# A change to a kernel

A Trainium2 kernel in raw Bass. Each change is traced through the code before it is run; then its result is given, and at the end why.

## The inputs

From the reference program:

~~~python
D_MODEL = 2048
BATCH = 1
SEQ = 256
DEPTH = 1
CHUNK = 64
SSM_EXPAND = 2
D_INNER = SSM_EXPAND * D_MODEL
SSM_HEAD_DIM = 64
SSM_HEADS = D_INNER // SSM_HEAD_DIM
SSM_GROUPS = 8
SSM_STATE = 128
CONV_K = 4
CONV_DIM = D_INNER + 2 * SSM_GROUPS * SSM_STATE
ATT_HEAD_DIM = 64
ATT_HEADS = D_MODEL // ATT_HEAD_DIM
ATT_KV_HEADS = 8
WINDOW = 128
WINDOW_CHUNKS = WINDOW // CHUNK
REL_BUCKETS = 32
REL_MAX_DIST = 128
D_FF = 4 * D_MODEL
EPS = 1e-6
Z_OFF = 0
XBC_OFF = Z_OFF + D_INNER
DT_OFF = XBC_OFF + CONV_DIM
Q_OFF = DT_OFF + SSM_HEADS
K_OFF = Q_OFF + ATT_HEADS * ATT_HEAD_DIM
V_OFF = K_OFF + ATT_KV_HEADS * ATT_HEAD_DIM
GA_OFF = V_OFF + ATT_KV_HEADS * ATT_HEAD_DIM
GB_OFF = GA_OFF + D_MODEL
IN_COLS = GB_OFF + D_MODEL
kernel_name = 'hybrid_ssd_swa_sink_encoder'
_drawn_inputs = setup_inputs
def setup_inputs(seed: int = 0) -> dict:
    key = jax.random.key(seed)
    ks = jax.random.split(key, 20)
    f32 = jnp.float32
    def nrm(k, shape, fan_in):
        return jax.random.normal(k, shape, f32) * (fan_in ** -0.5)
    x = jax.random.normal(ks[0], (BATCH, SEQ, D_MODEL), f32)
    rel_table = jax.random.normal(ks[1], (REL_BUCKETS, ATT_HEADS), f32) * 0.5
    norm1_w = 1.0 + 0.05 * jax.random.normal(ks[2], (DEPTH, D_MODEL), f32)
    w_in = nrm(ks[3], (DEPTH, D_MODEL, IN_COLS), D_MODEL)
    conv_w = nrm(ks[4], (DEPTH, CONV_K, CONV_DIM), CONV_K)
    conv_b = 0.02 * jax.random.normal(ks[5], (DEPTH, CONV_DIM), f32)
    dt0 = jnp.exp(jax.random.uniform(ks[6], (DEPTH, SSM_HEADS), f32,
                                     math.log(1e-3), math.log(1e-1)))
    dt_bias = dt0 + jnp.log(-jnp.expm1(-dt0))
    a_log = jnp.log(jax.random.uniform(ks[7], (DEPTH, SSM_HEADS), f32, 1.0, 16.0))
    d_skip = 1.0 + 0.05 * jax.random.normal(ks[8], (DEPTH, SSM_HEADS), f32)
    ssm_norm_w = 1.0 + 0.05 * jax.random.normal(ks[9], (DEPTH, D_INNER), f32)
    sinks = 0.5 * jax.random.normal(ks[10], (DEPTH, ATT_HEADS), f32)
    w_proj_ssm = nrm(ks[11], (DEPTH, D_INNER, D_MODEL), D_INNER)
    w_proj_attn = nrm(ks[12], (DEPTH, ATT_HEADS * ATT_HEAD_DIM, D_MODEL), ATT_HEADS * ATT_HEAD_DIM)
    w_out = nrm(ks[13], (DEPTH, D_MODEL, D_MODEL), D_MODEL)
    norm2_w = 1.0 + 0.05 * jax.random.normal(ks[14], (DEPTH, D_MODEL), f32)
    w_up = nrm(ks[15], (DEPTH, D_MODEL, D_FF), D_MODEL)
    w_down = nrm(ks[16], (DEPTH, D_FF, D_MODEL), D_FF)
    final_norm_w = 1.0 + 0.05 * jax.random.normal(ks[17], (D_MODEL,), f32)
    return {'x': x, 'rel_table': rel_table, 'norm1_w': norm1_w, 'w_in': w_in,
            'conv_w': conv_w, 'conv_b': conv_b, 'dt_bias': dt_bias, 'a_log': a_log,
            'd_skip': d_skip, 'ssm_norm_w': ssm_norm_w, 'sinks': sinks,
            'w_proj_ssm': w_proj_ssm, 'w_proj_attn': w_proj_attn, 'w_out': w_out,
            'norm2_w': norm2_w, 'w_up': w_up, 'w_down': w_down,
            'final_norm_w': final_norm_w}
def setup_inputs(seed=0):
    import zlib
    import numpy as np
    out = dict(_drawn_inputs(seed))
    spreads = {}
    factors = {'conv_b': 4.045, 'd_skip': 9.565, 'sinks': 8.0}
    for name, (base, spread) in spreads.items():
        noise = np.random.default_rng([zlib.crc32(name.encode()), seed]).standard_normal(out[name].shape)
        drawn = base * np.exp(spread * noise) if base else spread * noise
        out[name] = jnp.asarray(drawn.astype(out[name].dtype))
    for name, factor in factors.items():
        out[name] = (out[name] * factor).astype(out[name].dtype)
    return out
~~~

## The kernel

This version passes the check below. Parts that the changes do not touch are left out, as marked.

~~~python
from contextlib import ExitStack
import numpy as np
import concourse.bass as bass
from concourse import mybir
F32 = mybir.dt.float32
F32R = mybir.dt.float32r
ALU = mybir.AluOpType
ACT = mybir.ActivationFunctionType
AX = mybir.AxisListType
P = 128
T = 256
TB = T // P
D = 2048
DI = 4096
L = 64
NCH = T // L
SSM_H, SSM_G, NST = 64, 8, 128
HPG = SSM_H // SSM_G
# ... lines 19 to 34 left out
KT = D // P
KPU = 2
UPC = KT // KPU
# ... lines 38 to 42 left out
C_CONVB = C_CONVW + 4 * CONV_T
# ... lines 44 to 46 left out
C_SKIP = C_SSMN + DI // P
C_SINK = C_SKIP + DI // P
C_DTB = C_SINK + ATT_H
C_ALOG = C_DTB + 1
C_ALL = C_ALOG + 1
K_ID = 0
K_MASK = K_ID + P
SW = 3 * P
# ... lines 55 to 57 left out
class Lin:
# ... lines 59 to 67 left out
    def times(self, m):
        return Lin(self.c * m, [(k * m, r) for k, r in self.terms])
# ... lines 70 to 72 left out
    def val(self):
        v = self.c
        for k, r in self.terms:
            v = r * k + v
        return v
def at(base, step, i):
    return Lin(base + step * i) if isinstance(i, int) else Lin(base).along(step, i)
def cut_at_off(i, size, off):
    return slice(off + i * size, off + (i + 1) * size) if isinstance(i, int) else bass.ds(i * size + off, size)
def cut_at(i, size):
    return slice(i * size, (i + 1) * size) if isinstance(i, int) else bass.ds(i * size, size)
class Chunk:
    def __init__(self, unit, units, number):
        self.unit = unit
# ... lines 87 to 99 left out
U_MLP = U_OUT + 4 * UPC
HALF_U = 8 * UPC + 4 * 2 * UPC
# ... lines 102 to 107 left out
def x_chunk(g):
    return Chunk(at(U_X, 2 * UPC, g), UPC, at(N_X, 2, g))
def z_chunk(g):
    return Chunk(at(U_X + UPC, 2 * UPC, g), UPC, at(N_X + 1, 2, g))
# ... lines 112 to 127 left out
def up_chunk(half, j, pair=None):
    unit = Lin(U_MLP + j * UPC).along(HALF_U, half)
    number = Lin(N_MLP + j).along(HALF_N, half)
    if pair is not None:
        unit, number = unit.along(2 * UPC, pair), number.along(2, pair)
# ... lines 133 to 135 left out
def build(nc, x, w_in, w_ssm, w_att, w_out, w_up, w_down, rel_table, fnorm, cols_in, consts_in, onehot_in, out):
# ... lines 137 to 139 left out
    with ctx:
        def sb(name, shape, dt=F32, stack=ctx):
            return stack.enter_context(nc.sbuf_tensor(name, shape, dt))
        def sem(name):
            return ctx.enter_context(nc.semaphore(name))
# ... lines 145 to 149 left out
        cols = sb("cols", [P, C_ALL])
# ... lines 151 to 161 left out
        cbm = sb("cbm", [P, SSM_G, SW], stack=mix)
        dec = [sb(f"dec{n}", [P, 4, SW], stack=mix) for n in range(2)]
        xraw = sb("xraw", [P, 4, 3 + T], stack=mix)
        xc = sb("xc", [P, 4, T], stack=mix)
        x_fm = sb("x_fm", [P, 4, T], stack=mix)
        xdt = sb("xdt", [P, TB, CW], stack=mix)
        probs = sb("probs", [P, TB, CW], stack=mix)
        probsT = sb("probsT", [P, TB, CW], stack=mix)
        tmcols = sb("tmcols", [P, 4, SSM_H], stack=mix)
# ... lines 171 to 173 left out
        cb_g = sb("cb_g", [P, SW], stack=mix)
        smx = sb("smx", [P, 5, 8], stack=mix)
        mix.close()
        x_tm = y32[:, 0:16, :].rearrange("p (b j) t -> p b (j t)", b=TB)
        bc = y32[:, 0:16, :]
        dtw = y32[0:SSM_H, 16:32, :]
# ... lines 180 to 184 left out
        ms_g, rstd_g = sq[:, 2, :], sq[:, 3, :]
# ... lines 186 to 188 left out
        sga = sb("sga", [P, TB, CW], stack=mrg)
        sgb = sb("sgb", [P, TB, CW], stack=mrg)
        y_hi = sb("y_hi", [P, 32, T], F32R, stack=mrg)
        att_hi = sb("att_hi", [P, KT, T], F32R, stack=mrg)
        merged = sb("merged", [P, TB, D], stack=mrg)
        mrg.close()
        mlp = ExitStack()
        h_tm = sb("h_tm", [P, TB, D], stack=mlp)
        u2 = sb("u2", [P, TB, D], stack=mlp)
# ... lines 198 to 204 left out
        mp = ctx.enter_context(nc.psum_tensor("mp", [P, 4, 512], F32))
        loaded = [sem(f"loaded{n}") for n in range(RING)]
        hi_ready, lo_ready, unit_used = sem("hi_ready"), sem("lo_ready"), sem("unit_used")
        chunk_free = [sem(f"chunk_free{n}") for n in range(2)]
        x_loaded, small_loaded = sem("x_loaded"), sem("small_loaded")
        table_loaded = sem("table_loaded")
        ss_ready, stat_step, rstd_ready, xn_ready = sem("ss_ready"), sem("stat_step"), sem("rstd_ready"), sem("xn_ready")
        ln_ready, ln_step = sem("ln_ready"), sem("ln_step")
        tr_done, st_hi_done, st_lo_done = sem("tr_done"), sem("st_hi_done"), sem("st_lo_done")
        dt_step, dt_act, dt_ready = sem("dt_step"), sem("dt_act"), sem("dt_ready")
        dtT_done, tmcols_ready, rows_stored = sem("dtT_done"), sem("tmcols_ready"), sem("rows_stored")
        line_done, line_copied, skew_stored = sem("line_done"), sem("line_copied"), sem("skew_stored")
        pads_ready, kv_copied, kv_spread = sem("pads_ready"), sem("kv_copied"), sem("kv_spread")
# ... lines 218 to 224 stand in the diff
        pv_done, att_copied = sem("pv_done"), sem("att_copied")
# ... lines 226 to 232 stand in the diff
        relu_done, relu_sq, hT_hi_done, hT_lo_done = sem("relu_done"), sem("relu_sq"), sem("hT_hi_done"), sem("hT_lo_done")
        out_ready, stored = sem("out_ready"), sem("stored")
        def spread(ap, *dims):
            return bass.AP(ap.tensor, ap.offset, [list(ap.ap[0])] + [list(d) for d in dims])
        block = ctx.enter_context(nc.Block())
        @block.sync
        def _(sp):
            sp.dma_start(x_tm[:, 0, :], x[0:P, :]).then_inc(x_loaded, 16)
            sp.dma_start(x_tm[:, 1, :], x[P:T, :]).then_inc(x_loaded, 16)
            sp.dma_start(cols[:, :], cols_in).then_inc(small_loaded, 16)
            sp.dma_start(consts[:, :], consts_in).then_inc(small_loaded, 16)
            def unit(n, src):
# ... lines 245 to 248 left out
            def chunk(ch, w, col, row0=0):
                for u in range(ch.units):
# ... lines 251 to 253 left out
                    unit(ch.unit + u, src.rearrange("(k p) c -> p k c", p=P))
            for u in range(DT_UNITS):
                unit(Lin(u), w_in[u * (D // 2):(u + 1) * (D // 2), DT_OFF:DT_OFF + P].rearrange("(k p) c -> p k c", p=P))
# ... lines 257 to 262 left out
            chunk(x_chunk(0), w_in, XBC_OFF)
            with sp.Fori(0, SSM_G - 1) as g:
                chunk(z_chunk(g), w_in, g * CW + Z_OFF)
                chunk(next_x(g), w_in, g * CW + (XBC_OFF + CW))
            chunk(z_chunk(SSM_G - 1), w_in, Z_OFF + (SSM_G - 1) * CW)
# ... lines 268 to 284 left out
            for b in range(TB):
                sp.wait_ge(out_ready, b + 1)
                sp.dma_start(out[b * P:(b + 1) * P, :], u2[:, b, :]).then_inc(stored, 16)
            sp.wait_ge(stored, 16 * TB)
        @block.gpsimd
        def _(pool):
            pool.memset(kdup[:, :, 0:L], 0.0).then_inc(pads_ready, 1)
            pool.memset(v_win[0:L, 0, :], 0.0).then_inc(pads_ready, 1)
            pool.memset(xraw[:, :, 0:3], 0.0).then_inc(pads_ready, 1)
            def group_qkv(g):
                pool.tensor_copy(q_g[:, :, :], qatt[:, cut_at(g, 2), :]).then_inc(qkv_ready, 1)
                pool.tensor_copy(k_g[:, :], kdup[:, cut_at(g, 1), :].rearrange("p a t -> p (a t)")).then_inc(qkv_ready, 1)
                pool.tensor_copy(v_g[:, :, :], v_win[:, :, cut_at(g, HD)]).then_inc(qkv_ready, 1)
            def group(g):
                it = at(0, 1, g)
                pool.wait_ge(dec_exp, (it.times(2) + 1).val())
                pool.tensor_copy(cb_g[:, :], cbm[:, cut_at(g, 1), :].rearrange("p a t -> p (a t)")).then_inc(cb_step, 1)
                pool.wait_ge(cb_step, (it + 1).val())
                cb = spread(cb_g[:, :], (0, 4), (1, SW))
# ... lines 304 to 310 stand in the diff
                pool.tensor_tensor(sq[:, 0, :], sq[:, 0, :], sq[:, 1, :], ALU.add).then_inc(folded, 1)
            pool.wait_ge(chunk_free[1], q_chunk(3).left.val())
            pool.wait_ge(kv_spread, 64)
            group_qkv(0)
            pool.wait_ge(cbm_ready, SSM_G)
            with pool.Fori(0, SSM_G - 1) as g:
                group(g)
                pool.wait_ge(pv_done, g + 1)
                group_qkv(g + 1)
            group(SSM_G - 1)
        @block.scalar
        def _(act):
            def cut(n, count, hooks=None):
                for u in range(count):
                    for hook in (hooks or {}).get(u, ()):
                        hook()
                    m = n + u
                    slot = m.mod(RING)
                    act.wait_ge(loaded[slot], (m.over(RING) + 1).times(16).val())
                    if m.c >= RING:
                        act.wait_ge(unit_used, (m + (1 - RING)).val())
                    act.activation(w_hi[:, slot, :], raw[:, slot, :], ACT.Copy).then_inc(hi_ready, 1)
            def wait_full(ch):
                act.wait_ge(unit_used, ch.end.val())
            def cut_chunk(ch, hooks=None):
                cut(ch.unit, ch.units, hooks)
            def statistics(r, src):
                for b in range(TB):
# ... lines 339 to 341 left out
                act.activation(stat[:, 4:6], stat[:, 2:4], ACT.Ln).then_inc(ln_step, 1)
                act.wait_ge(ln_step, r + 1)
                act.activation(stat[:, 6:8], stat[:, 4:6], ACT.Exp, scale=-0.5).then_inc(ln_ready, 1)
            def u2_like(r):
                return (y32[:, 16:32, :].rearrange("p (b j) t -> p b (j t)", b=TB), u2, u2)[r]
            def stationary(r, wcol):
                for kp in range(KT // 2):
                    act.wait_ge(tr_done, 8 * r + kp + 1)
                    for j in range(2):
                        k = 2 * kp + j
                        src = mp[:, kp % 4, j * T:(j + 1) * T]
                        scale = 1.0 if wcol is None else cols[:, wcol + k:wcol + k + 1]
                        ins = act.activation(st_hi[:, k, :], src, ACT.Copy, scale=scale)
                        ins.then_inc(st_hi_done, 1)
# ... lines 356 to 361 left out
            cut(Lin(0), DT_UNITS)
            def bias_line():
                act.wait_ge(line_done, 1)
                act.activation(line_sb, mp[0:ATT_H, 3, 0:LINE], ACT.Copy).then_inc(line_copied, 1)
# ... lines 366 to 368 left out
            def dt_bias():
                act.wait_ge(unit_used, DT_UNITS)
                act.activation(dtw[:, 0, :], mp[0:SSM_H, 0, 0:T], ACT.Identity,
                               bias=cols[0:SSM_H, C_DTB:C_DTB + 1]).then_inc(dt_act, 1)
                act.activation(smx[0:SSM_H, 0, 0:1], cols[0:SSM_H, C_ALOG:C_ALOG + 1], ACT.Exp).then_inc(dt_act, 1)
            def dt_exp():
                act.wait_ge(dt_step, 2)
                act.activation(dtw[:, 2, :], dtw[:, 1, :], ACT.Exp).then_inc(dt_act, 1)
            def dt_ln():
                act.wait_ge(dt_step, 3)
                act.activation(dtw[:, 4, :], dtw[:, 3, :], ACT.Ln).then_inc(dt_act, 1)
            def store_rows():
                act.wait_ge(dt_ready, 1)
                rows = dtw[:, 10:13, :].rearrange("h a t -> h (a t)")
                for half in range(2):
                    act.dma_start(decay_rows[half], rows[:, half * SW:(half + 1) * SW]).then_inc(rows_stored, 16)
            def load_decays(g):
                for n in range(2):
                    for half in range(2):
                        first = g * HPG + 4 * n
                        src = decay_rows[half, first:first + 4] if isinstance(first, int) else decay_rows[half, bass.ds(first, 4)]
                        src = bass.AP(src.tensor, src.offset, [[0, L], [SW, 4], [1, SW]])
                        act.dma_start(dec[n][half * L:(half + 1) * L, :, :], src).then_inc(dec_loaded, 16)
# ... lines 392 to 414 left out
            def queries_out(j):
                ch = q_chunk(j)
                wait_full(ch)
                act.activation(qatt[:, 4 * j:4 * j + 4, :], banks(ch), ACT.Copy, scale=HD ** -0.5).then_inc(chunk_free[ch.bank], 1)
            def conv_in(ch):
                wait_full(ch)
                act.activation(xraw[:, :, 3:3 + T], banks(ch), ACT.Copy).then_inc(chunk_free[ch.bank], 1)
            def conv_silu(k, dst):
                act.wait_ge(conv_done, (k + 1).val())
                act.activation(dst, xc[:, :, :], ACT.Silu).then_inc(silu_done, 1)
# ... lines 425 to 427 left out
            for j in range(1, 4):
                cut_chunk(bc_chunk(j), {3: [lambda: conv_in(bc_chunk(j - 1))],
                                        6: [lambda: conv_silu(Lin(j - 1), bc[:, 4 * (j - 1):4 * j, :])]})
            cut_chunk(q_chunk(0), {3: [lambda: conv_in(bc_chunk(3))], 6: [lambda: conv_silu(Lin(3), bc[:, 12:16, :])]})
            for j in range(1, 4):
                cut_chunk(q_chunk(j), {3: [lambda: queries_out(j - 1)]})
            def first_loads():
                act.wait_ge(rows_stored, 32)
                load_decays(0)
                act.wait_ge(skew_stored, 16)
                load_bias(0)
            cut_chunk(x_chunk(0), {3: [lambda: queries_out(3)], 4: [first_loads]})
            def mixers(g, last):
# ... lines 441 to 448 stand in the diff
                    act.activation(probs[:, :, :], probs[:, :, :], ACT.Exp).then_inc(exped, 1)
                def probsT_out():
                    act.wait_ge(pT_done, (it + 1).val())
                    act.activation(probsT[:, :, :], mp[:, 0:2, :], ACT.Copy).then_inc(pT_copied, 1)
                def z_silu():
                    wait_full(z)
                    act.activation(zs[:, :, :], banks(z), ACT.Silu).then_inc(chunk_free[1], 1)
                def square():
                    act.wait_ge(gated, (it + 1).val())
                    act.activation(sq, y32[:, cut_at(g, 4), :], ACT.Square).then_inc(squared, 1)
                def att_out():
                    act.wait_ge(pv_done, (it + 1).val())
                    act.activation(qatt[:, cut_at(g, 2), :], mp[:, 0, :].rearrange("p (j t) -> p j t", j=2),
# ... lines 462 to 470 stand in the diff
                def next_decays():
# ... lines 472 to 482 stand in the diff
            mixers(SSM_G - 1, True)
            def gate(ch, dst):
                wait_full(ch)
                act.activation(dst, acc[ch.bank][:, :, :], ACT.Sigmoid).then_inc(chunk_free[ch.bank], 1)
            def cut_y(part):
                if part == 0:
                    act.wait_ge(y_out, 4 * SSM_G)
                if part < 8:
                    dst, src = y_hi[:, cut_at(part, 4), :], y32[:, cut_at(part, 4), :]
                else:
                    dst, src = att_hi[:, cut_at(part - 8, 4), :], qatt[:, cut_at(part - 8, 4), :]
                act.activation(dst, src, ACT.Copy).then_inc(y_hi_done, 1)
            cut_chunk(gb_chunk(0), {3: [lambda: gate(ga_chunk(0), sga[:, :, :])] + [lambda p=p: cut_y(p) for p in range(0, 4)],
                                    5: [lambda p=p: cut_y(p) for p in range(4, 8)],
                                    7: [lambda p=p: cut_y(p) for p in range(8, 12)]})
            def merge_gates(j, last):
                cut_chunk(ssm_chunk(j), {3: [lambda: gate(gb_chunk(j), sgb[:, :, :])]})
                cut_chunk(att_chunk(j))
                if not last:
                    cut_chunk(next_ga(j))
                    def gate_a():
                        act.wait_ge(chunk_free[0], ssm_chunk(j).left.val())
                        gate(next_ga(j), sga[:, :, :])
                    def sgb_used():
                        act.wait_ge(mg_done, at(2, 2, j).val())
# ... lines 508 to 511 left out
            cut(out_chunk(0).unit, RING)
            act.wait_ge(mg_done, 8)
            for b in range(TB):
# ... lines 515 to 517 left out
            cut(out_chunk(0).unit + RING, UPC - RING)
# ... lines 519 to 523 left out
            def up_hooks(half, j, pair=None):
                ch = up_chunk(half, j, pair)
                q = Lin(j).along(8, half)
                tiles = cut_at(j, 4)
# ... lines 528 to 530 left out
                def relu_():
                    wait_full(ch)
                    act.activation(relu[:, :, :], banks(ch), ACT.Relu).then_inc(chunk_free[ch.bank], 1)
# ... lines 534 to 554 left out
        def _(dve):
            def cut(n, count, hooks=None):
                for u in range(count):
                    for hook in (hooks or {}).get(u, ()):
                        hook()
                    m = n + u
                    slot = m.mod(RING)
                    dve.wait_ge(hi_ready, (m + 1).val())
                    dve.tensor_tensor(w_lo[:, slot, :], raw[:, slot, :], w_hi[:, slot, :], ALU.subtract).then_inc(lo_ready, 1)
# ... lines 564 to 567 left out
            def statistics(r, src, dst):
                dve.wait_ge(ss_ready, 2 * (r + 1))
                dve.tensor_scalar(stat[:, 2:4], stat[:, 0:2], 1.0 / D, EPS, ALU.mult, ALU.add).then_inc(stat_step, 1)
                dve.wait_ge(ln_ready, r + 1)
                y0, ms, t = stat[:, 6:8], stat[:, 2:4], stat[:, 8:10]
                dve.tensor_tensor(t, y0, y0, ALU.mult).then_inc(stat_step, 1)
                dve.wait_ge(stat_step, 4 * r + 2)
                dve.tensor_tensor(t, t, ms, ALU.mult).then_inc(stat_step, 1)
                dve.wait_ge(stat_step, 4 * r + 3)
                dve.tensor_scalar(t, t, -0.5, 1.5, ALU.mult, ALU.add).then_inc(stat_step, 1)
                dve.wait_ge(stat_step, 4 * r + 4)
                dve.tensor_tensor(stat[:, 10:12], y0, t, ALU.mult).then_inc(rstd_ready, 1)
                dve.wait_ge(rstd_ready, r + 1)
                if dst is not None:
                    for b in range(TB):
                        dve.tensor_scalar(dst[:, b, :], src[:, b, :], stat[:, 10 + b:11 + b], None, ALU.mult).then_inc(xn_ready, 1)
            def stationary(r, wcol):
                for kp in range(KT // 2):
                    for j in range(2):
# ... lines 587 to 589 left out
                        scale = 1.0 if wcol is None else cols[:, wcol + k:wcol + k + 1]
                        dve.scalar_tensor_tensor(st_lo[:, k, :], src, scale, st_hi[:, k, :],
                                                 ALU.mult, ALU.subtract).then_inc(st_lo_done, 1)
# ... lines 593 to 595 left out
            cut(Lin(0), DT_UNITS)
            def step(ins, s, count):
                ins.then_inc(s, 1)
                dve.wait_ge(s, count)
            def dt_a():
                dve.wait_ge(dt_act, 2)
                v = dtw[:, 0, :]
                step(dve.tensor_scalar(dtw[:, 1, :], v, -1.0, None, ALU.mult), dt_step, 1)
# ... lines 604 to 607 left out
            def dt_c():
# ... lines 609 to 611 left out
                step(dve.reciprocal(dtw[:, 5, :], dtw[:, 5, :]), dt_step, 7)
                dve.wait_ge(dt_act, 4)
                step(dve.tensor_tensor(dtw[:, 6, :], dtw[:, 6, :], dtw[:, 4, :], ALU.add), dt_step, 8)
                step(dve.tensor_tensor(dtw[:, 6, :], dtw[:, 6, :], dtw[:, 5, :], ALU.mult), dt_step, 9)
                step(dve.tensor_tensor(dtw[:, 6, :], dtw[:, 6, :], dtw[:, 2, :], ALU.mult), dt_step, 10)
                step(dve.scalar_tensor_tensor(dtw[:, 8, :], dtw[:, 0, :], 0.0, dtw[:, 6, :], ALU.max, ALU.add), dt_step, 11)
                step(dve.tensor_scalar(dtw[:, 9, :], dtw[:, 8, :], smx[0:SSM_H, 0, 0:1], -1.0, ALU.mult, ALU.mult), dt_step, 12)
            def cumulate():
# ... lines 620 to 631 left out
                s01, s12, s012 = smx[0:SSM_H, 2, 0:1], smx[0:SSM_H, 2, 1:2], smx[0:SSM_H, 2, 2:3]
# ... lines 633 to 639 left out
                lower, upper = rows[:, 0:SW].rearrange("h (c l) -> h c l", l=L), rows[:, SW:2 * SW].rearrange("h (c l) -> h c l", l=L)
                def put(dst, c, add, last=False):
                    if c is None:
                        ins = dve.memset(dst, 0.0)
                    elif add is None:
                        ins = dve.tensor_copy(dst, acs[:, c, :])
                    else:
                        ins = dve.tensor_scalar(dst, acs[:, c, :], add, None, ALU.add)
                    ins.then_inc(dt_ready if last else dt_step, 1)
                for k, (c, add) in enumerate([(0, None), (1, tot[0]), (2, s01), (3, s012), (2, None), (3, tot[2])]):
                    put(lower[:, k, :], c, add)
                for k, (c, add) in enumerate([(None, None), (1, None), (2, tot[1]), (3, s12), (None, None), (3, None)]):
# ... lines 652 to 658 stand in the diff
            def conv(k, tile0, ch):
                def half(t0):
                    def run():
                        if t0 == 0:
                            dve.wait_ge(chunk_free[ch.bank], ch.left.val())
                        base = k.times(15) + (4 * t0)
                        for tap in range(4):
                            for t in (t0, t0 + 1):
                                src = xraw[:, t, tap:tap + T]
                                wt = tile0 * 4 + (4 * t + C_CONVW + tap)
                                wcol = cols[:, cut_at(wt, 1)]
                                if tap == 0:
                                    ins = dve.tensor_scalar(xc[:, t, :], src, wcol, cols[:, cut_at(tile0 + (t + C_CONVB), 1)],
                                                            ALU.mult, ALU.add)
                                else:
                                    dve.wait_ge(conv_step, (base + (2 * (tap - 1) + (t - t0) + 1)).val())
                                    ins = dve.scalar_tensor_tensor(xc[:, t, :], src, wcol, xc[:, t, :], ALU.mult, ALU.add)
                                ins.then_inc(conv_done if (tap, t) == (3, 3) else conv_step, 1)
# ... lines 677 to 683 left out
            def mask_cb(g):
                dve.wait_ge(cb_done, g + 1)
                dve.tensor_tensor(cbm[:, g, :], mp[:, g % 4, 0:SW], mask, ALU.mult).then_inc(cbm_ready, 1)
            cut_chunk(q_chunk(1), {5: [lambda: mask_cb(0), lambda: mask_cb(1)], 6: [lambda: mask_cb(2), lambda: mask_cb(3)]})
            cut_chunk(q_chunk(2), {3: [lambda: mask_cb(4), lambda: mask_cb(5)], 4: [lambda: mask_cb(6), lambda: mask_cb(7)]})
            cut_chunk(q_chunk(3))
            cut_chunk(x_chunk(0))
# ... lines 691 to 707 stand in the diff
                    for e in range(2):
                        be = spread(bias_g[:, e, :], (0, TB), (2 * WIN, 2), (1, WIN))
                        ins = dve.tensor_tensor(probs[:, e, :].rearrange("p (b t k) -> p b t k", b=TB, t=2),
                                                mp[:, e, :].rearrange("p (b t k) -> p b t k", b=TB, t=2), be, ALU.add)
                    ins.then_inc(sm_step, 1)
                    dve.wait_ge(sm_step, (sm + 1).val())
                    dve.memset(probs[0:L, :, 0:2 * WIN].rearrange("p e (t k) -> p e t k", t=2)[:, :, :, 0:L], MASKED).then_inc(sm_step, 1)
# ... lines 715 to 723 stand in the diff
                def softmax_norm():
                    dve.wait_ge(exped, (it.times(2) + 2).val())
                    dve.tensor_reduce(den, pr, AX.X, ALU.add).then_inc(sm_step, 1)
                    dve.wait_ge(sm_step, (sm + 5).val())
                    dve.tensor_tensor(den, den, less, ALU.add).then_inc(sm_step, 1)
                    dve.wait_ge(sm_step, (sm + 6).val())
                    dve.reciprocal(rec, den).then_inc(sm_step, 1)
                    dve.wait_ge(sm_step, (sm + 7).val())
                    dve.tensor_tensor(pr, pr, spread(rec, (1, 8), (0, WIN)), ALU.mult).then_inc(probs_ready, 1)
                def times_dt():
                    dve.wait_ge(xT_done, (it + 1).val())
                    for blk in range(TB):
                        dts = spread(tmcols[:, blk, cut_at(g, HPG)], (1, HPG), (0, HD))
                        dve.tensor_tensor(xdt[:, blk, :].rearrange("p (h d) -> p h d", d=HD),
                                          mp[:, 2 + blk, :].rearrange("p (h d) -> p h d", d=HD), dts, ALU.mult).then_inc(xdt_ready, 1)
                yg = y32[:, cut_at(g, 4), :]
                def add_skip():
                    dve.wait_ge(y_done, (it + 1).val())
                    dve.wait_ge(silu_done, (it + 5).val())
                    for t in range(4):
                        src = mp[:, 2 + t // 2, (t % 2) * T:(t % 2 + 1) * T]
                        dve.scalar_tensor_tensor(yg[:, t, :], x_fm[:, t, :], cols[:, cut_at(g * 4 + (C_SKIP + t), 1)], src,
                                                 ALU.mult, ALU.add).then_inc(gate_step, 1)
                def gate():
                    dve.wait_ge(chunk_free[1], z.left.val())
                    dve.wait_ge(gate_step, at(4, 4, g).val())
                    dve.tensor_tensor(yg, yg, zs[:, :, :], ALU.mult).then_inc(gated, 1)
                def mean_square():
# ... lines 752 to 774 stand in the diff
            mixers(SSM_G - 1)
            def cut_y(part):
                dve.wait_ge(y_hi_done, part + 1)
                lo, full, hi, s = (y_lo, y32, y_hi, cut_at(part, 4)) if part < 8 else (att_lo, qatt, att_hi, cut_at(part - 8, 4))
                dve.tensor_tensor(lo[:, s, :], full[:, s, :], hi[:, s, :], ALU.subtract).then_inc(y_lo_done, 1)
            cut_chunk(gb_chunk(0), {4: [lambda p=p: cut_y(p) for p in range(0, 4)],
                                    6: [lambda p=p: cut_y(p) for p in range(4, 8)]})
            for p in range(8, 12):
                cut_y(p)
            def merge(j, last):
                ssm, att = ssm_chunk(j), att_chunk(j)
                def mcols(b):
                    return merged[:, b, cut_at(j, CW)]
                def ssm_part():
                    wait_full(ssm)
                    dve.wait_ge(chunk_free[0], ssm.turn.val())
                    for b in range(TB):
                        dve.tensor_tensor(mcols(b), acc[0][:, b, :], sga[:, b, :], ALU.mult).then_inc(mg_step if b == 0 else chunk_free[0], 1)
                def att_part():
                    wait_full(att)
                    dve.wait_ge(chunk_free[1], att.turn.val())
                    for b in range(TB):
                        dve.tensor_tensor(sgb[:, b, :], acc[1][:, b, :], sgb[:, b, :], ALU.mult).then_inc(mg_step if b == 0 else chunk_free[1], 1)
                    dve.wait_ge(chunk_free[0], ssm.left.val())
                    dve.wait_ge(chunk_free[1], att.left.val())
                    for b in range(TB):
# ... lines 801 to 806 left out
                else:
                    cut(out_chunk(0).unit, RING - 1)
                    att_part()
                    cut(out_chunk(0).unit + (RING - 1), 1)
# ... lines 811 to 814 left out
            def add_to_h(ch, j):
                wait_full(ch)
                for b in range(TB):
                    hs = h_tm[:, b, j * CW:(j + 1) * CW]
                    dve.tensor_tensor(hs, hs, acc[ch.bank][:, b, :], ALU.add).then_inc(h_step if b == 0 else chunk_free[ch.bank], 1)
            cut(out_chunk(0).unit + RING, UPC - RING)
# ... lines 821 to 826 left out
            def cut_h(half, j, pair=None):
                q = Lin(j).along(8, half)
                tiles = cut_at(j, 4)
# ... lines 830 to 832 left out
                def run():
                    dve.wait_ge(hT_hi_done, (q + 1).val())
                    dve.tensor_tensor(hT_lo[:, tiles, :], relu2[:, :, :], hT_hi[:, tiles, :], ALU.subtract).then_inc(hT_lo_done, 1)
# ... lines 836 to 848 left out
            for b in range(TB):
                dve.scalar_tensor_tensor(u2[:, b, :], h_tm[:, b, :], stat[:, 10 + b:11 + b], fw[:, :],
                                         ALU.mult, ALU.mult).then_inc(out_ready, 1)
        @block.tensor
        def _(pe):
# ... lines 854 to 856 left out
            def token_major(ch, hi, lo, hooks=None):
                nk = ch.units * KPU
                start_chunk(ch)
                for u in range(ch.units):
# ... lines 861 to 865 left out
                    for kk in range(KPU):
                        k = u * KPU + kk
                        wh, wl = (w[:, slot, kk * CW:(kk + 1) * CW] for w in (w_hi, w_lo))
                        for b in range(TB):
# ... lines 870 to 873 left out
                            mm = pe.matmul(o, lo[:, k, bs], wh, start=False, stop=(k == nk - 1))
                    mm.then_inc(unit_used, 1)
            def feature_major(ch, hooks=None):
                start_chunk(ch)
                for u in range(ch.units):
                    for hook in (hooks or {}).get(u, ()):
                        hook()
                    m = ch.unit + u
                    slot = m.mod(RING)
                    pe.wait_ge(lo_ready, (m + 1).val())
                    for kk in range(KPU):
                        k = u * KPU + kk
                        for t in range(4):
                            ws = slice(kk * CW + t * P, kk * CW + (t + 1) * P)
                            o = acc[ch.bank][:, t // 2, (t % 2) * T:(t % 2 + 1) * T]
                            pe.matmul(o, w_hi[:, slot, ws], st_hi[:, k, :], start=(k == 0 and t % 2 == 0), stop=False, skip_group_check=True)
                            pe.matmul(o, w_hi[:, slot, ws], st_lo[:, k, :], start=False, stop=False, skip_group_check=True)
                            mm = pe.matmul(o, w_lo[:, slot, ws], st_hi[:, k, :], start=False, stop=(k == KT - 1), skip_group_check=True)
                    mm.then_inc(unit_used, 1)
            def transposes(r, src):
                for kp in range(KT // 2):
                    if kp >= 4:
                        pe.wait_ge(st_lo_done, KT * r + 2 * (kp - 3))
                    for j in range(2):
                        for b in range(TB):
                            k = 2 * kp + j
                            mm = pe.transpose(mp[:, kp % 4, j * T + b * P:j * T + (b + 1) * P], src[:, b, k * P:(k + 1) * P], ident)
# ... lines 901 to 905 left out
            for u in range(DT_UNITS):
                pe.wait_ge(lo_ready, u + 1)
                for kk in range(UE // P):
                    k = u * (UE // P) + kk
                    ws = slice(kk * P, (kk + 1) * P)
                    o = mp[:, 0, 0:T]
# ... lines 912 to 916 left out
            pe.matmul(mp[0:ATT_H, 3, 0:LINE], relt_sb, onehot_sb, start=True, stop=True).then_inc(line_done, 1)
            feature_major(K_CHUNK)
            def dt_transposes():
                pe.wait_ge(dt_ready, 1)
                for n, tile in enumerate((8, 9)):
                    for blk in range(TB):
                        mm = pe.transpose(mp[:, 2, (2 * n + blk) * SSM_H:(2 * n + blk + 1) * SSM_H],
                                          dtw[:, tile, blk * P:(blk + 1) * P], ident[0:SSM_H, 0:SSM_H])
                mm.then_inc(dtT_done, 1)
            token_major(V_CHUNK, st_hi, st_lo)
            feature_major(bc_chunk(0), {3: [dt_transposes]})
            for j in range(1, 4):
                feature_major(bc_chunk(j))
            feature_major(q_chunk(0))
# ... lines 931 to 937 stand in the diff
                            pe.wait_ge(cbm_ready, g - 3)
                        b_, c_ = bc[:, g, :], bc[:, SSM_G + g, :]
                        pe.matmul(mp[:, g % 4, 0:T], b_[:, 0:P], c_, start=True, stop=True)
                        pe.matmul(mp[:, g % 4, T:SW], b_[:, P:T], c_[:, P:T], start=True, stop=True).then_inc(cb_done, 1)
                return [run]
            feature_major(q_chunk(1), {1: cb_products(range(4)), 6: cb_products(range(4, 8))})
            feature_major(q_chunk(2))
            feature_major(q_chunk(3))
            feature_major(x_chunk(0))
            pe.wait_ge(cbm_ready, SSM_G)
            def mixers(g, last):
                it = at(0, 1, g)
                def scores_ready():
                    pe.wait_ge(qkv_ready, at(3, 3, g).val())
                def scores():
                    for b in range(TB):
                        for h in range(4):
                            ps = slice((h % 2) * HD, (h % 2 + 1) * HD)
                            for e in range(2):
                                c = 2 * b + e
                                at_ = (2 * b + h // 2) * WIN
                                mm = pe.matmul(mp[e * L:(e + 1) * L, h % 2, at_:at_ + WIN],
                                               q_g[ps, h // 2, c * L:(c + 1) * L], k_g[ps, c * L:c * L + WIN], start=True, stop=True)
                    mm.then_inc(scores_done, 1)
                def x_transposes():
                    pe.wait_ge(silu_done, (it + 5).val())
                    for blk in range(TB):
                        for t in range(4):
                            mm = pe.transpose(mp[:, 2 + blk, t * P:(t + 1) * P], x_fm[:, t, blk * P:(blk + 1) * P], ident)
                    mm.then_inc(xT_done, 1)
                def p_transposes():
                    pe.wait_ge(probs_ready, (it + 1).val())
                    for b in range(TB):
                        for h in range(4):
                            hs = slice(h * WIN, (h + 1) * WIN)
                            mm = pe.transpose(mp[:, b, hs], probs[:, b, hs], ident)
                    mm.then_inc(pT_done, 1)
                def ssd():
                    pe.wait_ge(xdt_ready, at(2, 2, g).val())
                    pe.wait_ge(mix_ready, at(2, 2, g).val())
                    for h in range(HPG):
                        t, hp = h // 2, slice((h % 2) * HD, (h % 2 + 1) * HD)
                        hs = slice(h * HD, (h + 1) * HD)
                        d = dec[h // 4][:, h % 4, :]
                        o = mp[hp, 2 + t // 2, (t % 2) * T:(t % 2 + 1) * T]
                        pe.matmul(o, xdt[:, 0, hs], d[:, 0:T], start=True, stop=False)
                        mm = pe.matmul(o[:, P:T], xdt[:, 1, hs], d[:, T:SW], start=False, stop=True)
                    mm.then_inc(y_done, 1)
                def weighted_values():
                    pe.wait_ge(pT_copied, (it + 1).val())
                    for c in range(NCH):
                        for e in range(2):
                            o = mp[e * HD:(e + 1) * HD, 0, :].rearrange("p (t q) -> p t q", t=2)[:, :, c * L:(c + 1) * L]
                            pt = probsT[:, e, :].rearrange("p (b t q) -> p b t q", b=2, t=2)[:, c // 2, :, (c % 2) * L:(c % 2 + 1) * L]
                            mm = pe.matmul(o, v_g[:, c, :], pt, start=True, stop=True)
                    mm.then_inc(pv_done, 1)
# ... lines 994 to 1001 stand in the diff
                    feature_major(next_x(g), hooks)
                pe.wait_ge(att_copied, (it + 1).val())
                pe.wait_ge(ms_ready, (it + 1).val())
            with pe.Fori(0, SSM_G - 1) as g:
                mixers(g, False)
            mixers(SSM_G - 1, True)
            token_major(gb_chunk(0), st_hi, st_lo)
# ... lines 1009 to 1024 left out
            with pe.Fori(0, 2) as half:
                with pe.Fori(0, 4) as pair:
                    for j in range(2):
                        feature_major(up_chunk(half, j, pair))
                def all_h():
                    pe.wait_ge(hT_lo_done, at(8, 8, half).val())
                pe.wait_ge(hT_lo_done, at(7, 8, half).val())
# ... lines 1032 to 1041 left out
def kernel(x, rel_table, norm1_w, w_in, conv_w, conv_b, dt_bias, a_log, d_skip, ssm_norm_w, sinks,
# ... lines 1043 to 1047 left out
    def column(v):
        full = np.zeros((P, 1), np.float32)
        full[:SSM_H, 0] = np.asarray(v)
        return full
    cw = np.asarray(conv_w)[0].reshape(4, CONV_T, P).transpose(2, 1, 0).reshape(P, 4 * CONV_T)
    cols = np.concatenate([
# ... lines 1054 to 1078 left out
~~~

## The check

Each version is built for the chip and then run in the instruction-level simulator with its race detector on. The run must end, and the outputs must be finite and agree with the reference within bounds. A version can fail by a data race, a semaphore race, a deadlock, NaN or inf, wrong values, a read of memory that it has not written, or a refusal by the build. The simulator fills memory that was never written with NaN and refuses most reads of bytes that still belong to an earlier tile.

## Change 1, to the kernel above

~~~diff
--- before.py
+++ after.py
@@ -218,7 +218,7 @@
         q_copied = sem("q_copied")
         xraw_ready, conv_step, conv_done, silu_done = sem("xraw_ready"), sem("conv_step"), sem("conv_done"), sem("silu_done")
         cb_done, cbm_ready = sem("cb_done"), sem("cbm_ready")
-        dec_loaded, clamped, dec_exp, mix_ready = sem("dec_loaded"), sem("clamped"), sem("dec_exp"), sem("mix_ready")
+        dec_loaded, dec_exp, mix_ready = sem("dec_loaded"), sem("dec_exp"), sem("mix_ready")
         bias_loaded = sem("bias_loaded")
         scores_done, sm_step, shifted, exped = sem("scores_done"), sem("sm_step"), sem("shifted"), sem("exped")
         probs_ready, pT_done, pT_copied = sem("probs_ready"), sem("pT_done"), sem("pT_copied")
@@ -226,7 +226,7 @@
         xT_done, xdt_ready, y_done, z_ready = sem("xT_done"), sem("xdt_ready"), sem("y_done"), sem("z_ready")
         gate_step, gated, squared, sumsq_done = sem("gate_step"), sem("gated"), sem("squared"), sem("sumsq_done")
         cb_step, fold_step, folded = sem("cb_step"), sem("fold_step"), sem("folded")
-        gn_step, ms_ready, gn_ln, rstd0_ready, y_out = sem("gn_step"), sem("ms_ready"), sem("gn_ln"), sem("rstd0_ready"), sem("y_out")
+        gn_step, ms_ready, root_g_ready, y_out = sem("gn_step"), sem("ms_ready"), sem("root_g_ready"), sem("y_out")
         y_hi_done, y_lo_done = sem("y_hi_done"), sem("y_lo_done")
         qkv_ready, mg_step, mg_done = sem("qkv_ready"), sem("mg_step"), sem("mg_done")
         h_loaded, h_step, fw_loaded = sem("h_loaded"), sem("h_step"), sem("fw_loaded")
@@ -304,7 +304,7 @@
                 for k in range(2):
                     if k == 1:
                         pool.wait_ge(dec_exp, (it.times(2) + 2).val())
-                    pool.tensor_tensor(dec[k][:, :, :], dec[k][:, :, :], cb, ALU.mult).then_inc(mix_ready, 1)
+                    pool.scalar_tensor_tensor(dec[k][:, :, :], dec[k][:, :, :], 1.0, cb, ALU.min, ALU.mult).then_inc(mix_ready, 1)
                 pool.wait_ge(squared, (it + 1).val())
                 pool.tensor_tensor(sq[:, 0:2, :], sq[:, 0:2, :], sq[:, 2:4, :], ALU.add).then_inc(fold_step, 1)
                 pool.wait_ge(fold_step, (it + 1).val())
@@ -441,8 +441,13 @@
                 it = at(0, 1, g)
                 z = z_chunk(g)
                 def decay_exp(k):
-                    act.wait_ge(clamped, (it.times(2) + (k + 1)).val())
-                    act.activation(dec[k][:, :, :], dec[k][:, :, :], ACT.Exp).then_inc(dec_exp, 1)
+                    act.wait_ge(dec_loaded, at(64, 64, g).val())
+                    for h in range(4):
+                        for blk in range(TB):
+                            minus_s = tmcols[:, 2 + blk, cut_at(g * HPG + (4 * k + h), 1)]
+                            lo, hi = (0, T) if blk == 0 else (T, SW)
+                            ins = act.activation(dec[k][:, h, lo:hi], dec[k][:, h, lo:hi], ACT.Exp, bias=minus_s)
+                    ins.then_inc(dec_exp, 1)
                 def softmax_exp():
                     act.wait_ge(shifted, (it.times(2) + 2).val())
                     act.activation(smx[:, 1, :], smx[:, 1, :], ACT.Exp).then_inc(exped, 1)
@@ -462,9 +467,7 @@
                                    ACT.Copy).then_inc(att_copied, 1)
                 def group_rstd():
                     act.wait_ge(ms_ready, (it + 1).val())
-                    act.activation(rstd_g, ms_g, ACT.Ln).then_inc(gn_ln, 1)
-                    act.wait_ge(gn_ln, (it + 1).val())
-                    act.activation(rstd_g, rstd_g, ACT.Exp, scale=-0.5).then_inc(rstd0_ready, 1)
+                    act.activation(rstd_g, ms_g, ACT.Sqrt).then_inc(root_g_ready, 1)
                 def next_bias():
                     act.wait_ge(shifted, (it.times(2) + 2).val())
                     load_bias(g + 1)
@@ -472,11 +475,11 @@
                     act.wait_ge(y_done, (it + 1).val())
                     load_decays(g + 1)
                 hooks = {1: [lambda: decay_exp(0)], 2: [lambda: decay_exp(1)], 3: [lambda: conv_in(x_chunk(g))],
-                         6: [lambda: conv_silu(it + 4, x_fm[:, :, :])], 7: [softmax_exp],
-                         10: [probsT_out], 11: [z_silu], 13: [square, att_out], 15: [group_rstd]}
+                         6: [lambda: conv_silu(it + 4, x_fm[:, :, :])], 8: [softmax_exp],
+                         11: [probsT_out], 12: [z_silu], 13: [square], 14: [att_out], 15: [group_rstd]}
                 if not last:
-                    hooks[8] = [next_bias]
-                    hooks[12] = [next_decays]
+                    hooks[9] = [next_bias]
+                    hooks[13] = [next_decays, square]
                 cut(z.unit, 2 * UPC, hooks)
             with act.Fori(0, SSM_G - 1) as g:
                 mixers(g, False)
@@ -652,7 +655,9 @@
                     put(upper[:, k, :], c, add, last=(k == 5))
             def dt_columns():
                 dve.wait_ge(dtT_done, 1)
-                dve.tensor_copy(tmcols[:, :, :], mp[:, 2, 0:4 * SSM_H].rearrange("p (a h) -> p a h", a=4)).then_inc(tmcols_ready, 1)
+                both = mp[:, 2, 0:4 * SSM_H].rearrange("p (a h) -> p a h", a=4)
+                dve.tensor_copy(tmcols[:, 0:2, :], both[:, 0:2, :]).then_inc(tmcols_ready, 1)
+                dve.tensor_scalar(tmcols[:, 2:4, :], both[:, 2:4, :], -1.0, None, ALU.mult).then_inc(tmcols_ready, 1)
             cut_chunk(K_CHUNK, {5: [dt_a], 7: [dt_b]})
             cut_chunk(V_CHUNK, {2: [dt_c], 4: [cumulate]})
             cut_chunk(bc_chunk(0), {6: [dt_columns]})
@@ -691,17 +696,11 @@
             def mixers(g):
                 it = at(0, 1, g)
                 z = z_chunk(g)
-                def clamp(k):
-                    dve.wait_ge(dec_loaded, at(64, 64, g).val())
-                    for h in range(4):
-                        for blk in range(TB):
-                            s = tmcols[:, 2 + blk, cut_at(g * HPG + (4 * k + h), 1)]
-                            lo, hi = (0, T) if blk == 0 else (T, SW)
-                            ins = dve.tensor_scalar(dec[k][:, h, lo:hi], dec[k][:, h, lo:hi], s, 0.0, ALU.subtract, ALU.min)
-                    ins.then_inc(clamped, 1)
                 sm = it.times(7)
                 pr = probs[:, :, :].rearrange("p b (h k) -> p (b h) k", k=WIN)
                 mx, less, den, rec = (smx[:, n, :] for n in range(4))
+                sk = spread(cols[:, cut_at_off(g, 4, C_SINK)], (1, 2), (0, TB), (2, 2))
+                mx2 = mx.rearrange("p (e b t) -> p e b t", e=2, b=TB)
                 def softmax_max():
                     dve.wait_ge(scores_done, (it + 1).val())
                     dve.wait_ge(bias_loaded, at(32, 32, g).val())
@@ -715,9 +714,8 @@
                     dve.wait_ge(sm_step, (sm + 2).val())
                     dve.tensor_reduce(mx, pr, AX.X, ALU.max).then_inc(sm_step, 1)
                     dve.wait_ge(sm_step, (sm + 3).val())
-                    sk = spread(cols[:, cut_at_off(g, 4, C_SINK)], (1, 2), (0, TB), (2, 2))
-                    mx2 = mx.rearrange("p (e b t) -> p e b t", e=2, b=TB)
                     dve.tensor_tensor(mx2, mx2, sk, ALU.max).then_inc(sm_step, 1)
+                def softmax_shift():
                     dve.wait_ge(sm_step, (sm + 4).val())
                     dve.tensor_tensor(less.rearrange("p (e b t) -> p e b t", e=2, b=TB), sk, mx2, ALU.subtract).then_inc(shifted, 1)
                     dve.tensor_tensor(pr, pr, spread(mx, (1, 8), (0, WIN)), ALU.subtract).then_inc(shifted, 1)
@@ -752,23 +750,25 @@
                     dve.wait_ge(sumsq_done, (it + 1).val())
                     dve.tensor_scalar(ms_g, mp[:, 1, 0:T], 1.0 / (4 * P), EPS, ALU.mult, ALU.add).then_inc(ms_ready, 1)
                 def normalise():
-                    gn = it.times(4)
-                    dve.wait_ge(rstd0_ready, (it + 1).val())
+                    gn = it.times(5)
                     y0, ms, t_ = rstd_g, ms_g, sq[:, 0, :]
+                    dve.wait_ge(root_g_ready, (it + 1).val())
+                    dve.reciprocal(y0, y0).then_inc(gn_step, 1)
+                    dve.wait_ge(gn_step, (gn + 1).val())
                     dve.tensor_tensor(t_, y0, y0, ALU.mult).then_inc(gn_step, 1)
-                    dve.wait_ge(gn_step, (gn + 1).val())
+                    dve.wait_ge(gn_step, (gn + 2).val())
                     dve.tensor_tensor(t_, t_, ms, ALU.mult).then_inc(gn_step, 1)
-                    dve.wait_ge(gn_step, (gn + 2).val())
+                    dve.wait_ge(gn_step, (gn + 3).val())
                     dve.tensor_scalar(t_, t_, -0.5, 1.5, ALU.mult, ALU.add).then_inc(gn_step, 1)
-                    dve.wait_ge(gn_step, (gn + 3).val())
+                    dve.wait_ge(gn_step, (gn + 4).val())
                     dve.tensor_tensor(t_, y0, t_, ALU.mult).then_inc(gn_step, 1)
-                    dve.wait_ge(gn_step, (gn + 4).val())
+                    dve.wait_ge(gn_step, (gn + 5).val())
                     for t in range(4):
                         dve.scalar_tensor_tensor(yg[:, t, :], yg[:, t, :], cols[:, cut_at(g * 4 + (C_SSMN + t), 1)], t_,
                                                  ALU.mult, ALU.mult).then_inc(y_out, 1)
                 a, b = conv(it + 4, g * 4, x_chunk(g))
-                cut(z.unit, 2 * UPC, {0: [lambda: clamp(0)], 1: [lambda: clamp(1)], 4: a, 5: b, 6: [softmax_max],
-                                      8: [softmax_norm], 9: [times_dt], 11: [add_skip], 12: [gate], 15: [mean_square]})
+                cut(z.unit, 2 * UPC, {4: a, 5: b, 6: [softmax_max], 7: [softmax_shift],
+                                      8: [times_dt], 9: [softmax_norm], 12: [add_skip], 13: [gate], 15: [mean_square]})
                 normalise()
             with dve.Fori(0, SSM_G - 1) as g:
                 mixers(g)
@@ -931,7 +931,7 @@
             def cb_products(groups):
                 def run():
                     pe.wait_ge(silu_done, 4)
-                    pe.wait_ge(tmcols_ready, 1)
+                    pe.wait_ge(tmcols_ready, 2)
                     pe.wait_ge(line_copied, 1)
                     for g in groups:
                         if g >= 4:
@@ -994,8 +994,8 @@
                 def sums_of_squares():
                     pe.wait_ge(folded, (it + 1).val())
                     pe.matmul(mp[:, 1, 0:T], ones, sq[:, 0, :], start=True, stop=True).then_inc(sumsq_done, 1)
-                feature_major(z_chunk(g), {0: [scores_ready], 1: [scores], 4: [x_transposes], 6: [p_transposes], 7: [ssd]})
-                hooks = {1: [weighted_values], 4: [sums_of_squares]}
+                feature_major(z_chunk(g), {0: [scores_ready], 1: [scores], 4: [x_transposes], 7: [p_transposes]})
+                hooks = {0: [ssd], 2: [weighted_values], 4: [sums_of_squares]}
                 if last:
                     token_major(ga_chunk(0), st_hi, st_lo, hooks)
                 else:
~~~

### Trace

1. The hunks, in order.
   - Semaphores: `clamped`, `gn_ln` and `rstd0_ready` go; `root_g_ready` comes.
   - Pool: `tensor_tensor` on `dec[k]` becomes `scalar_tensor_tensor(..., 1.0, cb, ALU.min, ALU.mult)`.
   - ACT `decay_exp`: waits on `dec_loaded`, runs eight Exp instructions with a bias from `tmcols[:, 2 + blk]`.
   - ACT `group_rstd`: one Sqrt into `rstd_g`.
   - ACT hooks: softmax_exp 7→8, next_bias 8→9, probsT_out 10→11, z_silu 11→12, next_decays 12→13, att_out 13→14.
   - DVE `dt_columns`: two writes, the second negated, two increments.
   - DVE `clamp` is removed and `softmax_shift` is split off. times_dt moves to 8, softmax_norm to 9, add_skip to 12 and gate to 13.
   - DVE `normalise`: adds a reciprocal, five `gn_step` per group.
   - PE: `tmcols_ready` 2; p_transposes at 7, ssd at unit 8, weighted_values at 10.

2. Semaphore names. The printed increments and waits of `clamped`, `gn_ln` and `rstd0_ready` are all removed. `root_g_ready` rises once a group and is awaited at `it + 1`. No stale printed name remains.

3. Does ACT read `tmcols` in order? DVE writes both halves, each with an increment. PE waits `tmcols_ready, 2` inside `cb_products` of `q_chunk(1)`, then raises `unit_used`. ACT's `queries_out` waits on `unit_used` for the end of that chunk, before the mixers. The write is ordered before the read through PE. The second DVE operation reads bank 2 before PE reuses it for g=2, which the count of 2 covers.

4. Are the `dec` buffers ordered without `clamped`? `dec_loaded` reaches 64(g+1) after four DMAs of 16, and ACT waits for all of them. Only the eighth Exp increments `dec_exp`; ScalarE is a strict FIFO. Pool waits 2g+1 and 2g+2. PE waits `mix_ready` 2g+2 and raises `y_done`, and `next_decays` waits on `y_done` before reloading. The chain DMA, ACT, Pool, PE, DMA is closed. Slices 0:256 and 256:384 cover all 384 columns.

5. `hooks[13] = [next_decays, square]` replaces `[square]` in the non-last groups, so square runs once in g=0, g=3 and g=7 alike. `hooks[9]` overwrites nothing.

6. Can the new hook places deadlock? RING is not printed here; ACT cut u needs u+1-RING units used.
   - PE before unit 7 waits for `probs_ready`, from DVE hook 9. That needs ACT cut 8 and `exped` from ACT hook 8, which needs `shifted` from DVE hook 7. Seven units are used, so 9-RING ≤ 7, meaning RING ≥ 2.
   - The unchanged x_transposes at unit 4 waits on ACT hook 6, which needs cut 5: 6-RING ≤ 4, the same demand of 2. The passing version therefore already meets it.
   - PE before unit 8 needs `xdt_ready` (DVE hook 8) and `mix_ready` (ACT hooks 1 and 2).
   - PE before 10 needs ACT hook 11: cut 10 needs 11-RING ≤ 10.
   - PE before 12 needs Pool's fold after ACT hook 13, after DVE gate at 13, after z_silu at ACT 12. Cut 12 needs 13-RING ≤ 12.
   - att_out at 14 needs PE 10. group_rstd at 15 needs mean_square at DVE 15, which needs PE 12.
   Every edge points to an earlier place, for g=0, a middle g and g=7.

7. PSUM banks. Scores use banks 0 and 1, and softmax_max reads them before p_transposes, through `probs_ready`. times_dt reads banks 2 and 3 before ssd writes them, by `xdt_ready` 2g+2. weighted_values writes bank 0 after `pT_copied`. The sum of squares writes bank 1 after the same copy. att_out reads bank 0 alone. The closing waits on `att_copied` and `ms_ready` guard the next scores and transposes; add_skip precedes `ms_ready` on DVE. No collision appears.

8. Softmax counts. max makes steps 1 to 4, shift waits sm+4, norm waits sm+5, sm+6 and sm+7. Seven per group matches `it.times(7)`. times_dt between them touches no `sm_step`.

9. normalise: reciprocal is 1, then 2, 3, 4 and 5, each awaited at gn+1 to gn+5 with `gn = it.times(5)`. The value 1/sqrt(ms) plus one Newton step is as accurate as before. `ms_g` carries EPS, so no division by zero arises. The Trainium skill's ScalarE page on activation LUTs prefers a Sqrt paired with VectorE's reciprocal over Rsqrt.

10. Pool's instruction. Operands are SBUF, two free dimensions at most, an immediate 1.0. The Trainium skill does not say whether Pool takes this two-operator form, so a refusal remains a small risk.

11. Values. Before, `x - s` was limited to 0 before Exp. Now Exp sees `x - s` without a limit. How large is it? For an upper partition, `put` sets column chunk 0 to 0.0, so the argument is -s_j, the sum of dt·A inside one 64-step chunk. Within a chunk, columns earlier than j also give a positive argument.

12. Size. `a_log` gives A up to 16; `dt_bias` inverts dt0 up to 0.1, about -2.25. With a roughly unit-variance projection, the mean softplus there is about 0.155. A head near that corner sums 64 × 0.155 × 16 ≈ 159. Exp overflows fp32 at about 88.7, which needs dt0·A near 0.87. About 4% of the draws meet this, so two or so of 64 heads, over four chunks. Inf in `dec` is likely.

13. Does the inf reach an output? Pool computes min(inf, 1) = 1, then times `cb`, where the mask gives 0. No inf·0 arises and the mathematics is exact: min(exp(v), 1) equals exp(min(v, 0)). The final values stay finite. The inf stands only in `dec` between ACT and Pool, yet a check of finiteness on instruction results would meet it there.

14. Weighing. Ordering, banks and counts all close; the riskiest ordered access, ACT's `tmcols` read, closes by `pe.wait_ge(tmcols_ready, 2)`. The remaining faults are the likely fp32 overflow in the unclamped Exp, met in a mixer group holding a fast-decaying head, and less likely a refusal of Pool's instruction. The forecast is that inf on the way is the first failure, with a clean pass close behind if an intermediate inf is tolerated.

Verdict before the run: it produces NaN or inf (chance of passing: 45 in 100).

### Result

The version was refused by the build.

~~~text
ValueError: I-1592: Engine Pool is invalid for TensorScalarPtr instruction. Must be DVE. A scalar_tensor_tensor runs only on the Vector engine (DVE), and the compiler refuses the program. Use nc.vector.scalar_tensor_tensor
  line 1076, in kernel: build(nc, *args)
  line 289, in build: @block.gpsimd
  line 317, in _: group(g)
  line 307, in group: pool.scalar_tensor_tensor(dec[k][:, :, :], dec[k][:, :, :], 1.0, cb, ALU.min, ALU.mult).then_inc(mix_ready, 1)
~~~

## Trying a fix

Step 10 named this refusal as a risk. The build rejects I-1592, the `pool.scalar_tensor_tensor` at line 307, called from line 317, because Pool cannot run it. Change 1 put it there. The repair issues the same fused minimum and product on DVE, the engine the message requires, and keeps `mix_ready`.

~~~diff
--- before.py
+++ after.py
@@ -298,12 +298,4 @@
             def group(g):
                 it = at(0, 1, g)
-                pool.wait_ge(dec_exp, (it.times(2) + 1).val())
-                pool.tensor_copy(cb_g[:, :], cbm[:, cut_at(g, 1), :].rearrange("p a t -> p (a t)")).then_inc(cb_step, 1)
-                pool.wait_ge(cb_step, (it + 1).val())
-                cb = spread(cb_g[:, :], (0, 4), (1, SW))
-                for k in range(2):
-                    if k == 1:
-                        pool.wait_ge(dec_exp, (it.times(2) + 2).val())
-                    pool.scalar_tensor_tensor(dec[k][:, :, :], dec[k][:, :, :], 1.0, cb, ALU.min, ALU.mult).then_inc(mix_ready, 1)
                 pool.wait_ge(squared, (it + 1).val())
                 pool.tensor_tensor(sq[:, 0:2, :], sq[:, 0:2, :], sq[:, 2:4, :], ALU.add).then_inc(fold_step, 1)
@@ -697,4 +689,9 @@
                 it = at(0, 1, g)
                 z = z_chunk(g)
+                def mix_decays(k):
+                    dve.wait_ge(cbm_ready, SSM_G)
+                    dve.wait_ge(dec_exp, (it.times(2) + (k + 1)).val())
+                    cb = spread(cbm[:, cut_at(g, 1), :], (0, 4), (1, SW))
+                    dve.scalar_tensor_tensor(dec[k][:, :, :], dec[k][:, :, :], 1.0, cb, ALU.min, ALU.mult).then_inc(mix_ready, 1)
                 sm = it.times(7)
                 pr = probs[:, :, :].rearrange("p b (h k) -> p (b h) k", k=WIN)
@@ -768,5 +765,6 @@
                                                  ALU.mult, ALU.mult).then_inc(y_out, 1)
                 a, b = conv(it + 4, g * 4, x_chunk(g))
-                cut(z.unit, 2 * UPC, {4: a, 5: b, 6: [softmax_max], 7: [softmax_shift],
+                cut(z.unit, 2 * UPC, {2: [lambda: mix_decays(0)], 3: [lambda: mix_decays(1)],
+                                      4: a, 5: b, 6: [softmax_max], 7: [softmax_shift],
                                       8: [times_dt], 9: [softmax_norm], 12: [add_skip], 13: [gate], 15: [mean_square]})
                 normalise()
~~~

DVE accepts the form, and `mix_ready` still rises twice a group. Hooks 2 and 3 follow ACT hooks 1 and 2, so no new cycle is visible. Reading `cbm` after `cbm_ready` removes the need for `cb_g`. The remaining risks are an ordering that rested on Pool's removed waits, and the overflow of the unclamped Exp, which the refusal hid: its inf becomes 1 here unless the check rejects it at the Exp. Chance of passing: 72 in 100.

The patched version produced NaN or inf.

~~~text
NonfiniteError: dt.float32@dec0_set+640:[[1536, 128], [1, 128]]_acted has 66 nonfinite elements, 0.40283203125%
~~~

### A second try, on top of the first

The first try cured the refusal; the overflow that it hid now shows. The message names `dec0_set`, with 66 of 128 × 128 values nonfinite. A row holds 4 × 384 = 1536 values, and offset 640 is 384 + 256: head index 1, slice T:SW of `dec[0]`, one of the eight Exp instructions in `decay_exp(0)`. Steps 11 to 13 foresaw it: change 1 removed the limit at 0 before Exp, so a large positive `x - s` overflows, and the later `ALU.min` comes after the inf is written. The argument must be at most 0 before Exp. Relu of `s - x`, then Exp at scale -1.0, supplies this on ACT without returning `clamp` to DVE. The bias then has to be s, so `dt_columns` must no longer negate, and a counted wait must separate the two passes.

~~~diff
--- before.py
+++ after.py
@@ -219,5 +219,5 @@
         xraw_ready, conv_step, conv_done, silu_done = sem("xraw_ready"), sem("conv_step"), sem("conv_done"), sem("silu_done")
         cb_done, cbm_ready = sem("cb_done"), sem("cbm_ready")
-        dec_loaded, dec_exp, mix_ready = sem("dec_loaded"), sem("dec_exp"), sem("mix_ready")
+        dec_loaded, clamped, dec_exp, mix_ready = sem("dec_loaded"), sem("clamped"), sem("dec_exp"), sem("mix_ready")
         bias_loaded = sem("bias_loaded")
         scores_done, sm_step, shifted, exped = sem("scores_done"), sem("sm_step"), sem("shifted"), sem("exped")
@@ -437,8 +437,9 @@
                     for h in range(4):
                         for blk in range(TB):
-                            minus_s = tmcols[:, 2 + blk, cut_at(g * HPG + (4 * k + h), 1)]
+                            s = tmcols[:, 2 + blk, cut_at(g * HPG + (4 * k + h), 1)]
                             lo, hi = (0, T) if blk == 0 else (T, SW)
-                            ins = act.activation(dec[k][:, h, lo:hi], dec[k][:, h, lo:hi], ACT.Exp, bias=minus_s)
-                    ins.then_inc(dec_exp, 1)
+                            act.activation(dec[k][:, h, lo:hi], dec[k][:, h, lo:hi], ACT.Relu, bias=s, scale=-1.0).then_inc(clamped, 1)
+                    act.wait_ge(clamped, at(8 * (k + 1), 16, g).val())
+                    act.activation(dec[k][:, :, :], dec[k][:, :, :], ACT.Exp, scale=-1.0).then_inc(dec_exp, 1)
                 def softmax_exp():
                     act.wait_ge(shifted, (it.times(2) + 2).val())
@@ -650,5 +651,5 @@
                 both = mp[:, 2, 0:4 * SSM_H].rearrange("p (a h) -> p a h", a=4)
                 dve.tensor_copy(tmcols[:, 0:2, :], both[:, 0:2, :]).then_inc(tmcols_ready, 1)
-                dve.tensor_scalar(tmcols[:, 2:4, :], both[:, 2:4, :], -1.0, None, ALU.mult).then_inc(tmcols_ready, 1)
+                dve.tensor_copy(tmcols[:, 2:4, :], both[:, 2:4, :]).then_inc(tmcols_ready, 1)
             cut_chunk(K_CHUNK, {5: [dt_a], 7: [dt_b]})
             cut_chunk(V_CHUNK, {2: [dt_c], 4: [cumulate]})
~~~

Exp now sees -max(s - x, 0), which equals min(x - s, 0), so it cannot overflow. Eight Relu increments for each k make 16 a group, matching waits at 16g + 8 and 16g + 16, all on ACT, so no cycle arises. `dec_exp` still rises twice. The remaining risk is a race or wrong value further on that the stop at Exp hid, such as an ordering that the moved hooks changed. Chance of passing: 80 in 100.

The patched version passed the check.

The last run confirms that both faults are gone under the check; the patched version was not run on a chip. The patch cures them. It gives up Pool's share of the product, now on DVE, and the negated columns; a Pool `tensor_tensor` could have kept the product. `cb_g` and `cb_step` stay declared but unused at the printed places. "The argument must be at most 0 before Exp" is too strict: it has only to stay below the overflow point near 88.7, since `ALU.min` caps the rest.

## Why change 1 failed

The first rule comes from the build: a `scalar_tensor_tensor` belongs to the Vector engine, whatever its operands. Before the change, Pool issued a plain `tensor_tensor` there, and the limit was applied by DVE's `clamp`.

The second rule comes from the first patched run: the check stops at a nonfinite result of an activation, such as this Exp, even where the next instruction would make it finite. A limit placed after Exp bounds the value handed on, but not the value that Exp writes. DVE's `clamp` had protected these lines by bounding the argument beforehand. The two forms agree in exact arithmetic, since min(exp(v), 1) equals exp(min(v, 0)), yet only the second keeps the intermediate finite.

On a chip. The build refuses this version, so no program exists and nothing reaches a chip.

The trace in hindsight. Step 10 met the line and did not settle it. It listed SBUF operands, dimensions and the immediate, then left the engine as "a small risk". It left the question of the engine open and gave it little weight, though nothing it had listed bears on which engine may issue the instruction. The printed code held a hint: every other printed `scalar_tensor_tensor` is issued by `dve`, while Pool used only `memset`, `tensor_copy` and `tensor_tensor`. That is a pattern, and the builder's rule is what settles it.

Step 14 ranked badly. A refusal by the build precedes any value seen in a run, so an open legality question should have stood ahead of a possible inf.

The overflow of steps 11 to 13 was real and stood behind the refusal. The first patched version showed it in `dec[0]`, and so confirmed the closing doubt of step 13, that a finiteness check on instruction results would meet the inf. The printed check speaks of finite outputs, which by itself did not settle that point. The run does not test step 12's count of heads.

To carry over. When a change fuses two elementwise operations into one instruction, check that the engine issuing it accepts that instruction, apart from operand memory and shape. `scalar_tensor_tensor` is refused on Pool, and a build refusal outranks any fault that needs a run. When a limit moves from before an Exp to after it, check the size of the unlimited argument too.
